# A change to a kernel

A Trainium2 kernel in raw Bass. Each change is traced through the code before it is run; then its result is given, and at the end why.

## The inputs

From the reference program:

~~~python
D_MODEL = 1024
BATCH = 1
SEQ = 256
DEPTH = 2
DEC_BATCH = 8
DEC_SEQ = 1
PAST_LEN = 2048
PAGE_SIZE = 128
TOK_WIDTH = 3 * D_MODEL // 4
MEM_WIDTH = D_MODEL // 4
MIX_WIDTH = TOK_WIDTH + MEM_WIDTH
MEM_HEADS = 4
MEM_HEAD_DIM = MEM_WIDTH // MEM_HEADS
N_MEM = 256
RWKV_HEAD_DIM = 64
RWKV_HEADS = TOK_WIDTH // RWKV_HEAD_DIM
RWKV_DECAY_RANK = 64
RWKV_A_RANK = 64
RWKV_GATE_RANK = 128
RWKV_GN_EPS = 64e-5
GLA_HEADS = 4
GLA_K_WIDTH = TOK_WIDTH // 2
GLA_DK = GLA_K_WIDTH // GLA_HEADS
GLA_DV = TOK_WIDTH // GLA_HEADS
GLA_GATE_RANK = 16
GLA_TAU = 16.0
GLA_CHUNK = 64
IN_COLS = 3 * TOK_WIDTH + MEM_WIDTH
N_GROUPS = 4
EXPERTS_PER_GROUP = 8
N_EXPERTS = N_GROUPS * EXPERTS_PER_GROUP
TOP_K_IN_GROUP = 2
EXPERT_FF = D_MODEL // 2
MOE_BLOCK = 128
N_RWKV_LAYERS = (DEPTH + 1) // 2
N_GLA_LAYERS = DEPTH // 2
NORM_EPS = 1e-6
kernel_name = 'hybrid_rwkv7_gla_memxattn_hmoe_step'
~~~

The reference program's inputs, by name, type and shape:

~~~text
x_prompt: float32 [1, 256, 1024]
x_sample: float32 [8, 1, 1024]
mem_prompt: float32 [1, 256, 1024]
state_rwkv_S: float32 [1, 8, 12, 64, 64]
state_rwkv_shift: float32 [1, 8, 1024]
state_gla_S: float32 [1, 8, 4, 96, 192]
cache_mem_k: float32 [2, 8, 256, 4, 64]
cache_mem_v: float32 [2, 8, 256, 4, 64]
norm_mix_g: float32 [2, 1024]
norm_ffn_g: float32 [2, 1024]
norm_mem_g: float32 [2, 1024]
norm_final_g: float32 [1024]
w_in: float32 [2, 1024, 2560]
w_out: float32 [2, 1024, 1024]
w_mem_kv: float32 [2, 1024, 512]
rw_mu: float32 [1, 6, 1024]
rw_w0: float32 [1, 768]
rw_w1: float32 [1, 1024, 64]
rw_w2: float32 [1, 64, 768]
rw_a0: float32 [1, 768]
rw_a1: float32 [1, 1024, 64]
rw_a2: float32 [1, 64, 768]
rw_g1: float32 [1, 1024, 128]
rw_g2: float32 [1, 128, 768]
rw_k_k: float32 [1, 768]
rw_k_a: float32 [1, 768]
rw_r_k: float32 [1, 12, 64]
rw_ln_g: float32 [1, 768]
rw_ln_b: float32 [1, 768]
gla_a1: float32 [1, 1024, 16]
gla_a2: float32 [1, 16, 384]
gla_ab: float32 [1, 384]
gla_norm_g: float32 [1, 192]
router_wg: float32 [2, 1024, 4]
router_bg: float32 [2, 4]
router_we: float32 [2, 1024, 32]
router_be: float32 [2, 32]
exp_w_up: float32 [2, 32, 1024, 1024]
exp_w_down: float32 [2, 32, 512, 1024]
~~~

## The kernel

This version passes the check below. Parts that the changes do not touch are left out, as marked.

~~~python
from contextlib import ExitStack
import numpy as np
import concourse.bass as bass
from concourse import mybir
ALU = mybir.AluOpType
ACT = mybir.ActivationFunctionType
F32 = mybir.dt.float32
I32 = mybir.dt.int32
U32 = mybir.dt.uint32
AXX = mybir.AxisListType.X
D = 1024
KT = D // 128
TP = 256
TS = 8
T = TP + TS
# ... lines 16 to 18 left out
C = 64
NCH = TP // C
PAIRS = TOK // 128
TILES = [(0, 128), (128, 128), (256, TS)]
# ... lines 23 to 28 stand in the diff
FF = 512
CAP = 32
STRIPS = 128 // CAP
SLOT = D // 128 * D + FF // 128 * D
# ... lines 33 to 68 left out
def c_ps_at(c, name, half):
    return 2 * ORDER.index((c, name)) + half + 1
def c_at(c, name, half):
    mine = [r for r in ORDER if ROUNDS[r[1]] == ROUNDS[name]]
    return 2 * mine.index((c, name)) + half + 1
# ... lines 74 to 77 left out
REST = {"pe": ("xg", "up", "down"), "act": ("tanh", "nat"), "dve": ("G", "xs", "q", "act", "actT")}
def rest_at(it, name):
    steps = next(v for v in REST.values() if name in v)
# ... lines 81 to 87 stand in the diff
rw1 r_pe1 r_act1 r_dve1 ryw1
stored out_stored
vec_in vecT_ps vecT masks lora_in chunk_in0 chunk_in1 chunk_in2 pj_ps pj_out shift_stored
mm_in mm_ss mm_rs memg_in memg_ps memg mm_T_ps mm_T mm_T1 kv_stored kv1_stored
# ... lines 92 to 94 left out
half_rs half_mixed dec_in dec_mul dec_sum dec_half dec_vec x_out act_chain dve_chain pool_chain""".split()
def build(nc, A, O, dbg=None):
    with ExitStack() as ctx:
        s = {n: ctx.enter_context(nc.semaphore(n)) for n in SEMS}
        def sb(name, cols, dt=F32, rows=128):
            return ctx.enter_context(nc.sbuf_tensor(name, [rows, cols], dt))
        WIDTHS = {"slot0": SLOT, "slot1": SLOT, "h": 3 * D, "hT": KT * T, "gain": D, "mixedT": (KT + 2) * T, "arena": 13600}
        over = {n: sb(n, w) for n, w in WIDTHS.items()}
# ... lines 103 to 107 left out
        wdn_third = [over[n][:, 0:2 * D].rearrange("p (k n) -> p k n", k=2) for n in ("hT", "mixedT")]
        down_unit = lambda sl, f: wdn[sl][:, f, :] if sl < THIRD else wdn_third[f // 2][:, f % 2, :]
        x = sb("x", 3 * D)[:, :].rearrange("p (t d) -> p t d", t=3)
        h = over["h"][:, :].rearrange("p (t d) -> p t d", t=3)
        hT = over["hT"][:, :].rearrange("p (k t) -> p k t", k=KT)
        gain = over["gain"]
        ident = sb("ident", 128)
        before = sb("before", 128)
        ones = sb("ones", 128)
        iota_rank = sb("iota_rank", CAP + RROWS)
        iota_e = sb("iota_e", NE)
        iota_g = sb("iota_g", NE)
        valid = sb("valid", 3)
        cst = sb("cst", 8)
        vecT = sb("vecT", 90)
        dm = sb("dm", 7 * C)[:, :].rearrange("p (m n) -> p m n", m=7)
        upto = sb("upto", 128)
        block64 = sb("block64", 128)
# ... lines 126 to 132 stand in the diff
        def carve(n):
            a = arena[:, pos[0]:pos[0] + n]
            pos[0] += n
# ... lines 136 to 138 left out
        st = carve(16)
        mm_st = arena[:, 1024 + 8:1024 + 16]
        wr = carve(KT * 36).rearrange("p (k n) -> p k n", k=KT)
        br = carve(36)
        lg = carve(3 * 36).rearrange("p (t n) -> p t n", t=3)
# ... lines 144 to 179 left out
        ps = [ctx.enter_context(nc.psum_tensor(f"bank{i}", [128, 512], F32)) for i in range(8)]
# ... lines 181 to 190 left out
        vrawg = arena[:, 13472:13600]
        AT = [AR + 128, 5408]
        att = []
        for at in AT:
# ... lines 195 to 286 left out
            def link(ins):
                n[0] += 1
                ins.then_inc(sem, 1)
                eng.wait_ge(sem, n[0])
            return link
        def load_up(sp, e, sl, l, sems):
            for u, sem in enumerate(sems):
                load_up_half(sp, e, sl, l, u, sem)
        def load_up_half(sp, e, sl, l, u, sem):
            ks = slice(u * KT // 2, (u + 1) * KT // 2)
            sp.dma_start(wup[sl][:, ks, :], A["exp_w_up"][l, bass.ds(e, 1)].rearrange("e (p k) n -> p (e k) n", p=128)[:, ks, :]).then_inc(sem, 16)
        def load_down(sp, e, sl, l, sem):
            w = A["exp_w_down"][l, bass.ds(e, 1)].rearrange("e (p k) n -> p (e k) n", p=128)
# ... lines 300 to 305 left out
        def _(sp):
# ... lines 307 to 315 left out
            def load_memory(l):
                sp.dma_start(att[l][0], A["mem_prompt"][0].rearrange("(m p) d -> p m d", p=128)).then_inc(s["mm_in"], 16)
            def load_cache(l, name, to, sem):
                for m in range(2):
                    sp.dma_start(to[:, m], A[name][l].rearrange("b (m p) h d -> m p b (h d)", p=128)[m]).then_inc(s[sem], 16)
            def load_w_mem(l):
                load_chunk(lambda b: [k3(b, KT)], [A["w_mem_kv"][l].rearrange("(k p) n -> p k n", p=128)])
            def load_w_in(l, n):
                c0, w = W_IN[l][n]
                load_chunk(lambda b: [k3(b[:, 0:KT * w], KT)], [A["w_in"][l].rearrange("(k p) n -> p k n", p=128)[:, :, c0:c0 + w]])
            for l in range(DEPTH):
# ... lines 327 to 332 stand in the diff
                    sp.dma_start(vraw[0:48, :], A["rw_mu"][0].rearrange("j (k c) -> (j k) c", c=128)).then_inc(s["vec_in"], 16)
                    for n, name in enumerate(("rw_w0", "rw_a0", "rw_k_k", "rw_k_a", "rw_r_k", "rw_ln_g", "rw_ln_b")):
                        v = A[name][0].rearrange("(k c) -> k c", c=128) if name != "rw_r_k" else A[name][0].rearrange("(k u) c -> k (u c)", u=2)
                        sp.dma_start(vraw[48 + 6 * n:54 + 6 * n, :], v).then_inc(s["vec_in"], 16)
                    sp.dma_start(gain[:, :], A["norm_mix_g"][0:1, :].broadcast_to([128, D])).then_inc(s["gain_loaded"], 16)
                    load_w_in(0, 0)
                    load_w_mem(1)
                def small_loads():
                    sp.dma_start(lw1, A["rw_w1"][0].rearrange("(k p) n -> p k n", p=128)).then_inc(s["lora_in"], 16)
                    sp.dma_start(la1, A["rw_a1"][0].rearrange("(k p) n -> p k n", p=128)).then_inc(s["lora_in"], 16)
                    sp.dma_start(lg1, A["rw_g1"][0].rearrange("(k p) n -> p k n", p=128)).then_inc(s["lora_in"], 16)
                    sp.dma_start(lw2[0:64, :], A["rw_w2"][0]).then_inc(s["lora_in"], 16)
                    sp.dma_start(la2[0:64, :], A["rw_a2"][0]).then_inc(s["lora_in"], 16)
                    sp.dma_start(lg2, A["rw_g2"][0]).then_inc(s["lora_in"], 16)
                if l == 1:
                    sp.wait_ge(s["x_new"], 3)
                    sp.dma_start(vraw1[0:4, 0:96], A["gla_ab"][0].rearrange("(k c) -> k c", c=96)).then_inc(s["vec_in"], 16)
                    sp.dma_start(ga1, A["gla_a1"][0].rearrange("(k p) n -> p k n", p=128)).then_inc(s["lora_in"], 16)
                    sp.dma_start(gN, A["gla_norm_g"][0:1, :].broadcast_to([128, 192])).then_inc(s["lora_in"], 16)
                    sp.dma_start(ga2[0:16, :], A["gla_a2"][0]).then_inc(s["lora_in"], 16)
# ... lines 353 to 359 left out
                if l == 0:
                    state = lambda a: a[0].rearrange("b (q u) i j -> u (b q) (i j)", u=2)
                    sp.wait_ge(s["pj_ps"], tiles_through(5))
                    for u in range(2):
                        sp.dma_start(wch[2][sample_rows[u], :], state(A["state_rwkv_S"])[u]).then_inc(s["dec_in"], 16)
# ... lines 365 to 373 left out
                sp.dma_start(gain[:, :], A["norm_ffn_g"][l:l + 1, :].broadcast_to([128, D])).then_inc(s["gain_loaded"], 16)
                sp.dma_start(wr[:, :, 0:4], A["router_wg"][l].rearrange("(k p) n -> p k n", p=128)).then_inc(s["router_w"], 16)
                sp.dma_start(wr[:, :, 4:36], A["router_we"][l].rearrange("(k p) n -> p k n", p=128)).then_inc(s["router_w"], 16)
                sp.dma_start(br[:, 0:4], A["router_bg"][l:l + 1, :].broadcast_to([128, 4])).then_inc(s["router_w"], 16)
                sp.dma_start(br[:, 4:36], A["router_be"][l:l + 1, :].broadcast_to([128, 32])).then_inc(s["router_w"], 16)
# ... lines 379 to 399 left out
                sp.wait_ge(s["norm_h"], 6 * (l + 1))
                next_gain = A["norm_mix_g"][1:2, :] if l == 0 else A["norm_final_g"].rearrange("(a d) -> a d", a=1)
                sp.dma_start(gain[:, :], next_gain.broadcast_to([128, D])).then_inc(s["gain_loaded"], 16)
# ... lines 403 to 435 left out
            for n, t in enumerate(ORDER_T):
                sp.wait_ge(s["norm_h"], 13 + n)
# ... lines 438 to 446 left out
        def _(pool):
# ... lines 448 to 479 left out
            pool.memset(cst[:, 1:2], 0.0).then_inc(s["consts"], 1)
            pool.wait_ge(s["consts"], 1)
# ... lines 482 to 485 left out
            def norm_scale(n):
                for pos, t in enumerate(ORDER_T):
                    m = TILES[t][1]
                    pool.wait_ge(s["norm_ss"], 3 * (n - 1) + pos + 1)
                    rsqrt(st[0:m, 8 + t:9 + t], st[0:m, t:t + 1], 1.0, m).then_inc(s["norm_rs"], 1)
            def mixer0():
# ... lines 492 to 494 left out
                pool.wait_ge(s["norm_h"], 3)
                pool.dma_start(shn[0:TS, :], A["state_rwkv_shift"][0]).then_inc(s["shift_in"], 16)
# ... lines 497 to 515 left out
                for n, v in enumerate((vr, vk, vv, vkk, vb, E2)):
                    if n == 2:
                        pool.wait_ge(s["pj_out"], 45)
# ... lines 519 to 539 left out
            def mixer1():
                pool.wait_ge(s["sat_out"], 2)
                pool.dma_start(gS[0:96, :, :, :].rearrange("p b h e -> p (b h) e"), A["state_gla_S"][0].rearrange("b h d e -> d (b h) e")).then_inc(s["gla_in"], 16)
# ... lines 543 to 548 left out
                def rms(cols):
                    rsqrt(grs[:, cols], gss[:, cols], 1.0 / 192).then_inc(s["g_rms"], 1)
# ... lines 551 to 557 left out
            def store_kv(l):
                kvn = att[l][3]
                pool.wait_ge(s["pj_out"], (2, 6)[l])
# ... lines 561 to 564 left out
                for strip in range(STRIPS):
                    pool.dma_start(dst[bass.ds(row, CAP), strip * DW:(strip + 1) * DW], ynat[strip * CAP:(strip + 1) * CAP, :]).then_inc(s_wr, 16)
            def gather_rows(src, index, k, s_done, buf):
                for t, (_, n) in enumerate(TILES):
# ... lines 569 to 574 stand in the diff
                with pool.If(more > 0):
                    with pool.Fori(0, NE) as e:
                        with pool.Fori(0, STEPS_REST) as b:
# ... lines 578 to 587 left out
                if l == 0:
                    select(1).then_inc(s["consts"], 1)
        NEEDS = {"X2": ("NT",), "X2T": ("NT",), "U1": ("X2T", "NT"), "X4": ("X2T",), "X4T": ("X2T",), "U2": ("X4T", "U1"), "X8T": ("X4T",),
                 "U3": ("X8T", "U2"), "W1": ("U3",), "RHS": ("Vn", "MT"), "S0": ("RHS", "U3"), "H1": ("S0", "W1"), "H2": ("H1",), "H3": ("H2",),
# ... lines 592 to 605 stand in the diff
                if tn[0] >= 2:
                    pe.wait_ge(s["pj_out"], tn[0] - 1)
                return ps[tn[0] % 2]
            def tile_done(last):
                tn[0] += 1
# ... lines 611 to 620 left out
            def product(w, m, rhs, kt=KT, rows=128, n=T):
# ... lines 622 to 625 left out
            def memory_T():
                mem = att[0][0]
                pe.wait_ge(s["mm_in"], 16)
                for k in range(KT):
                    for m in range(2):
                        last = pe.transpose(ps[2 + k // 2][:, 256 * (k % 2) + 128 * m:256 * (k % 2) + 128 * (m + 1)], mem[:, m, k * 128:(k + 1) * 128], ident[:, :])
# ... lines 632 to 639 left out
            def small_T():
                pe.wait_ge(s["consts"], 1)
                pe.wait_ge(s["vec_in"], 16 * 8)
                pe.transpose(ps[7][:, 0:90], vraw[0:90, :], ident[0:90, 0:90]).then_inc(s["vecT_ps"], 1)
                pe.wait_ge(s["memg"], 1)
# ... lines 645 to 647 left out
            def memory0():
# ... lines 649 to 654 left out
                pe.wait_ge(s["pj_out"], tn[0])
# ... lines 656 to 675 left out
            def gates1():
                base = tn[0]
                pe.wait_ge(s["lora_in"], 144)
                product(lambda k: ga1[:, k, :], 16, lambda k: hT[:, k, :])
                buf = k3(chunk_in()[:, 0:KT * 384], KT)
                for i in range(4):
                    product(lambda k: buf[:, k, 96 * i:96 * (i + 1)], 96, lambda k: hT[:, k, :])
# ... lines 683 to 686 left out
                yield
            def attention(l):
                mem, gmem, memT, kvn, kT, qT, qs, smx, snx, ssm, srs, sc_s, sp_s, spT = att[l]
# ... lines 690 to 696 stand in the diff
                pe.wait_ge(s["pj_out"], tn[0])
                if l == 0:
                    pe.wait_ge(s["vecT"], 1)
                for hd in range(4):
                    rows = slice(64 * (hd % 2), 64 * (hd % 2) + 64)
                    for t in range(2):
                        last = pe.matmul(ps[4 + hd][:, 256 * t:256 * (t + 1)], qT[rows, hd // 2, 128 * t:128 * (t + 1)], kT[rows, hd // 2, :],
                                         start=True, stop=True)
                    last.then_inc(s["sc_ps"], 1)
                for q in range(2):
                    last = pe.transpose(ps[3][0:TS, 128 * q:128 * (q + 1)], qT[:, q, TP:T], ident[:, :])
                last.then_inc(s["qn_ps"], 1)
                if l == 0:
# ... lines 710 to 713 left out
                    for k in range(KT):
                        last = pe.transpose(ps[3][:, 256 + TS * k:256 + TS * (k + 1)], shn[0:TS, 128 * k:128 * (k + 1)], ident[0:TS, 0:TS])
                    last.then_inc(s["shiftT_ps"], 1)
                for hd in range(4):
                    pe.wait_ge(s["sc_prob"], 4 * l + hd + 1)
                    for m in range(2):
                        for t in range(2):
                            last = pe.transpose(ps[4 + hd][:, 256 * m + 128 * t:256 * m + 128 * (t + 1)], P[:, hd, t, 128 * m:128 * (m + 1)], ident[:, :])
                    last.then_inc(s["pT_ps"], 1)
                for hd in range(4):
                    pe.wait_ge(s["pT"], 4 * l + hd + 1)
                    rows = slice(64 * (hd % 2), 64 * (hd % 2) + 64)
# ... lines 726 to 730 left out
                pe.wait_ge(s["consts"], l + 1)
                if l == 1:
                    other = gates1()
                    pe.wait_ge(s["vec_in"], 16 * 9)
                    pe.transpose(ps[3][0:96, 504:508], vraw1[0:4, 0:96], ident[0:4, 0:4]).then_inc(s["vecT_ps"], 1)
# ... lines 736 to 746 left out
                for m in range(2):
                    last = pe.transpose(ps[3][:, 32 * m:32 * (m + 1)], sp_s[0:32, 128 * m:128 * (m + 1)], ident[0:32, 0:32])
# ... lines 749 to 763 left out
                for n in range(4):
                    last = pe.transpose(ps[3][:, 128 * n:128 * (n + 1)], sat[l][:, 128 * n:128 * (n + 1)], ident[:, :])
                last.then_inc(s["satT_ps"], 1)
            begun = []
            def first_steps(n, ks=(KT - 2, KT - 1)):
                if len(begun) == n:
                    begun.append(k3(chunk_in(), KT))
                for k in ks:
                    last = pe.matmul(ps[(tn[0] + n) % 2][:, :], mixedT[:, k, 0:128], begun[n][:, k, :], start=(k == KT - 2), stop=(k == KT - 3))
                return last
            def output(l, then=lambda: None, steps=range(KT - 2)):
                buf = list(begun)
# ... lines 776 to 784 stand in the diff
                    c, m = TILES[t]
                    if t == 1:
                        transpose_h(2 * l + 2, 0)
                    for n in range(2):
                        if t == 0:
                            for k in steps:
                                last = pe.matmul(ps[tn[0] % 2][:, :], mixedT[:, k, c:c + m], buf[n][:, k, :], start=False, stop=(k == KT - 3))
                            tile_done(last)
# ... lines 793 to 798 stand in the diff
                                for j, rows in enumerate(SQ):
                                    last = pe.matmul(p[rows, 0:128], mixedT[:, k, c:c + m], buf[n][:, k, 128 * j:128 * (j + 1)],
                                                     start=(k == 0), stop=(k == KT - 1))
                        tile_done(last)
                        if t == 1 and n == 0:
                            logits(0)
# ... lines 805 to 812 stand in the diff
                    last = pe.matmul(ps[2 + q][:, 0:T], block64[:, :], src[:, q, :], start=True, stop=True)
                last.then_inc(s["sum_ps"], 1)
            def mixer0():
                def columns(xi, chunks, behind=lambda q: None):
# ... lines 817 to 828 left out
                for xi, (w, m) in enumerate(((lw1, 64), (la1, 64), (lg1, 128))):
                    pe.wait_ge(s["xj"], xi + 1)
                    product(lambda k: w[:, k, :], m, lambda k: blended(xi)[:, k, :])
                base = tn[0]
                def decay_and_rate(q):
                    if q == 0:
                        pe.wait_ge(s["pj_out"], base - 1)
# ... lines 836 to 847 left out
                def sample_vectors():
                    pe.wait_ge(s["dec_vec"], 1)
                    for n in range(6):
                        for u in range(2):
                            rows = slice(64 * u, 64 * u + 64)
# ... lines 853 to 859 left out
                def heads(term, u, q):
                    rows = slice(64 * u, 64 * u + 64)
# ... lines 862 to 880 left out
                pe.wait_ge(s["pj_out"], tn[0])
# ... lines 882 to 926 left out
            def mixer1():
# ... lines 928 to 953 left out
                pe.wait_ge(s["pj_out"], base + 13)
# ... lines 955 to 958 left out
                pe.wait_ge(s["pj_out"], base + 14)
# ... lines 960 to 996 left out
                pe.wait_ge(s["pj_out"], base + 18)
# ... lines 998 to 1028 left out
            def finish1():
# ... lines 1030 to 1034 left out
                for n in range(2):
                    pe.wait_ge(s["pj_out"], tn[0])
# ... lines 1037 to 1054 left out
                return last
            def down_f(slot_j, f, bank):
                for strip in range(STRIPS):
                    last = pe.matmul(ps[bank][strip * CAP:(strip + 1) * CAP, 0:DW], actT[:, f, :],
# ... lines 1059 to 1066 stand in the diff
                    memory0()
                attention(l)
                (mixer0, mixer1)[l]()
                (lambda: output(0, steps=range(3, KT - 2)), finish1)[l]()
                def rank(out, t, mats):
                    for n, (u, mat) in enumerate(mats):
                        mu = TILES[u][1]
# ... lines 1074 to 1086 left out
                def places_T(g):
                    pe.wait_ge(s["m_S4"], quads + g + 1)
                    for t, (c, m) in enumerate(TILES):
                        last = pe.transpose(ps[4][:, c:c + m], S4[0:m, t].rearrange("p j n -> p (j n)"), ident[0:m, 0:m])
                    last.then_inc(s["m_S4T_ps"], 1)
                def rows_sum(n, bank):
                    if n < SUMS - 1:
                        c = TILES[n // 2][0]
# ... lines 1095 to 1137 left out
                def quad(g, final=False):
                    at = [loads[1] + 32 * g, loads[0] + 32 * g + 16, loads[1] + 32 * g + 16, loads[0] + 32 * g + 32]
# ... lines 1140 to 1183 left out
        def _(act):
            link = chain(act, s["act_chain"])
            def norm_scale(n, t):
                _, m = TILES[t]
                pos = ORDER_T.index(t)
                if n == 1:
                    act.wait_ge(s["x_loaded"], 32)
                else:
                    act.wait_ge(s["x_out" if n % 2 == 0 else "x_new"], 3 * ((n - 2) // 2) + pos + 1)
# ... lines 1193 to 1201 stand in the diff
            def tanh_gate(bank, s_done):
                act.activation(ex, ps[bank][:, 0:FW], ACT.Tanh, scale=0.5).then_inc(s_done, 1)
            def nat_out(bank, s_done):
# ... lines 1205 to 1209 left out
            tn = [0]
            def out(dst, m, n=T, func=ACT.Copy, **kw):
                act.wait_ge(s["pj_ps"], tn[0] + 1)
                act.activation(dst, ps[tn[0] % 2][0:m, 0:n], func, **kw).then_inc(s["pj_out"], 1)
                tn[0] += 1
            def attention(l):
                mem, gmem, memT, kvn, kT, qT, qs, smx, snx, ssm, srs, sc_s, sp_s, spT = att[l]
                if l == 0:
                    act.wait_ge(s["memg"], 1)
                    for k in range(KT):
                        act.wait_ge(s["mm_T_ps"], k // 2 + 1)
                        act.activation(memT[:, k, :], ps[2 + k // 2][:, 256 * (k % 2):256 * (k % 2 + 1)], ACT.Identity, scale=mem_g[:, k:k + 1]).then_inc(s["mm_T"], 1)
# ... lines 1222 to 1225 left out
                    for t in ORDER_T:
# ... lines 1227 to 1253 left out
                act.copy(mixedT[:, m0:m0 + 2, 0:TP], ps[2][:, :].rearrange("p (a b) -> p a b", a=2)).then_inc(s["at_out"], 1)
# ... lines 1255 to 1277 left out
                for hp in range(2):
                    for u in range(2):
                        rows = slice(64 * u, 64 * u + 64)
# ... lines 1281 to 1283 left out
            def mixer0():
# ... lines 1285 to 1290 left out
                act.wait_ge(s["pj_out"], tn[0])
# ... lines 1292 to 1303 left out
                act.activation(E1, SC[:, :, 0:TP], ACT.Exp, scale=-DECAY).then_inc(s["t_act"], 1)
                r_and_gate(3)
                act.activation(E0, SC[:, :, 0:TP], ACT.Exp, scale=DECAY).then_inc(s["t_act"], 1)
                act.wait_ge(s["t_act"], 2)
                act.activation(E2[:, :, TP:T], vld[:, :, TP:T], ACT.Exp, scale=-DECAY, bias=cst[:, 7:8])
                act.activation(E2[:, :, 0:TP], vld[:, :, 0:TP], ACT.Exp, scale=-DECAY, bias=cst[:, 5:6]).then_inc(s["t_act"], 1)
# ... lines 1310 to 1321 left out
                for c, name in ORDER:
# ... lines 1323 to 1325 left out
                    if (c, name) == (NCH - 1, "Y"):
                        act.wait_ge(s["qn_ps"], 3)
                        for u in range(2):
                            rows = slice(64 * u, 64 * u + 64)
# ... lines 1330 to 1344 left out
            def mixer1():
# ... lines 1346 to 1353 left out
                act.activation(gdec[0:96], gl[0:96, :, TP:T], ACT.Exp).then_inc(s["t_act"], 1)
# ... lines 1355 to 1360 left out
                act.activation(ge[0:96, :, 0:TP], ge[0:96, :, 0:TP], ACT.Exp).then_inc(s["t_act"], 1)
# ... lines 1362 to 1368 left out
                for t in range(2):
                    act.wait_ge(s["g_ps"], 6 + t)
                    for v in range(2):
                        rows = slice(64 * v, 64 * v + 64)
                        last = act.copy(gkn[2 * t + v][rows, :], ps[2 + t][rows, 0:384])
                    last.then_inc(s["g_act"], 1)
                def gate(dst, sg, n):
                    act.wait_ge(s["pj_ps"], tn[0] + 1)
                    p = ps[tn[0] % 2][:, 0:n]
                    act.copy(dst, p)
                    act.activation(sg, p, ACT.Tanh, scale=0.5).then_inc(s["pj_out"], 1)
# ... lines 1380 to 1403 left out
                act.copy(mixedT[:, 0:6, TP:T], ps[6][:, 0:6 * TS].rearrange("p (k b) -> p k b", k=6)).then_inc(s["mixed"], 1)
                mixed_out(1, 19)
            for l in range(DEPTH):
                attention(l)
                (mixer0, mixer1)[l]()
                tn[0] += 6
                n = 2 * l + 2
                norm_scale(n, 0)
# ... lines 1412 to 1419 stand in the diff
                    act.activation(gt[:, t, 0:4], gt[:, t, 0:4], ACT.Exp)
                act.activation(gt[:, :, 4], gt[:, :, 4], ACT.Exp).then_inc(s["gate_e"], 1)
                def quad(g, first=False, final=False):
# ... lines 1423 to 1448 left out
            for t in ORDER_T:
                norm_scale(5, t)
        @block.vector
        def _(dve):
            link = chain(dve, s["dve_chain"])
            def norm(n, t):
                _, m = TILES[t]
                dve.wait_ge(s["gain_loaded"], 16 * n)
                dve.wait_ge(s["norm_rs"], 3 * (n - 1) + ORDER_T.index(t) + 1)
                dve.scalar_tensor_tensor(out=h[0:m, t, :], in0=x[0:m, t, :], scalar=st[0:m, 8 + t:9 + t], in1=gain[0:m, :],
                                         op0=ALU.mult, op1=ALU.mult).then_inc(s["norm_h"], 1)
            def route_start(l):
                link(dve.memset(lg, 0.0))
                link(dve.memset(g8, -BIG))
                link(dve.memset(R[:, :, NE:NE + 2], 0.0))
                dve.wait_ge(s["router_w"], 64 * (l + 1))
# ... lines 1465 to 1471 stand in the diff
                link(dve.tensor_copy(i8f[:, t, :], idx_u[:, t, :]))
                link(dve.tensor_scalar(tmp32[:, t, :], iota_g[:, :], i8f[:, t, 0:1], -1.0, ALU.is_equal, ALU.add))
                link(dve.scalar_tensor_tensor(out=em[:, t, :], in0=tmp32[:, t, :], scalar=BIG, in1=lg[:, t, 4:36], op0=ALU.mult, op1=ALU.add))
                link(dve.max(m8e[:, t, :], em[:, t, :]))
                link(dve.max_index(idx_u[:, t, :], m8e[:, t, :], em[:, t, :]))
                link(dve.tensor_copy(i8e[:, t, :], idx_u[:, t, :]))
                for k, a in enumerate((a1, a2)):
                    link(dve.tensor_scalar(a[:, t, :], iota_e[:, :], i8e[:, t, k:k + 1], valid[:, t:t + 1], ALU.is_equal, ALU.mult))
                dve.tensor_tensor(asum[:, t, :], a1[:, t, :], a2[:, t, :], ALU.add).then_inc(s["gates"], 1)
# ... lines 1481 to 1494 left out
            def gates(l):
                link(dve.tensor_tensor(gt[:, :, 0:4], lg[:, :, 0:4], m8[:, :, 0:1].broadcast_to([128, 3, 4]), ALU.subtract))
                dve.tensor_tensor(gt[:, :, 4:5], m8e[:, :, 1:2], m8e[:, :, 0:1], ALU.subtract).then_inc(s["logits"], 1)
# ... lines 1498 to 1500 left out
                for k, a in enumerate((a1, a2)):
# ... lines 1502 to 1519 left out
            def onehot(e, step, s_done):
                dve.tensor_tensor(G, iota_rank[:, bass.ds(CAP * step, CAP)].unsqueeze(1).broadcast_to([128, 3, CAP]),
                                  R[:, :, bass.ds(e, 1)].broadcast_to([128, 3, CAP]), ALU.is_equal).then_inc(s_done, 1)
# ... lines 1523 to 1531 left out
            def mark(ins, name, value):
                ins.then_inc(s[name], 1)
                dve.wait_ge(s[name], value)
# ... lines 1535 to 1542 left out
            def masks_():
# ... lines 1544 to 1548 left out
                for n, m in enumerate((mlow, mup, moff, moff, before, upto, ident)):
                    for u in range(2):
                        rows = slice(64 * u, 64 * u + 64)
                        dve.tensor_copy(dm[rows, n, :], m[rows, 64 * u:64 * u + 64])
                link(dve.memset(sq[:, 0:1], 0.0))
            def attention(l):
# ... lines 1555 to 1579 left out
                mark(dve.tensor_reduce(sc_s, KC.rearrange("p m b (h d) -> p (m b h) d", d=64), AXX, ALU.add), "s_score", l + 1)
                dve.wait_ge(s["sT_ps"], l + 1)
                link(dve.tensor_reduce(smx[0:32, 0:1], ps[3][0:32, 0:N_MEM], AXX, ALU.max))
                mark(dve.tensor_scalar(snx[0:32, 0:1], smx[0:32, 0:1], -0.125, None, ALU.mult), "s_max", l + 1)
                dve.wait_ge(s["s_exp"], l + 1)
                link(dve.reciprocal(srs[0:32, 0:1], ssm[0:32, 0:1]))
                mark(dve.tensor_scalar(sp_s[0:32, :], sp_s[0:32, :], srs[0:32, 0:1], None, ALU.mult), "s_prob", l + 1)
                if l == 1:
                    dve.wait_ge(s["sat_out"], 2)
            def output(l):
                done = FREE[0][-1] + FREE[1][-1] * l - 6
                route_start(l)
                for t in ORDER_T:
                    m = TILES[t][1]
                    for n in range(2):
# ... lines 1595 to 1600 left out
                        else:
                            for j, rows in enumerate(SQ):
                                cols = slice(512 * n + 128 * j, 512 * n + 128 * (j + 1))
                                last = dve.tensor_tensor(x[0:m, t, cols], p[rows, 0:128], x[0:m, t, cols], ALU.add)
                        last.then_inc(s["pj_out"], 1)
# ... lines 1606 to 1619 stand in the diff
                T0, T1, T2 = (a[:, 0:PAIRS, :] for a in TT)
                xx = TT[0]
                done = {3: 8, 4: 9, 5: 25}
                def blend(i, j):
                    if i in done:
                        dve.wait_ge(s["pj_ps"], done[i])
                    for k in range(KT):
                        last = dve.scalar_tensor_tensor(out=blended(i)[:, k, :], in0=xx[:, k, :], scalar=vecT[:, 8 * j + k:8 * j + k + 1], in1=hT[:, k, :],
# ... lines 1628 to 1634 left out
                dve.wait_ge(s["pj_out"], 25)
                link(dve.tensor_tensor(vkk, vk, vec(V_KK), ALU.mult))
                mark(dve.tensor_tensor(vL, vkk, vkk, ALU.mult), "t_dve", 1)
                blend(5, 3)
                pc = slice(0, TP)
                dve.wait_ge(s["pj_out"], 26)
# ... lines 1641 to 1646 left out
                mark(dve.tensor_tensor(vld[:, :, pc], SC[:, :, pc], vld[:, :, pc], ALU.subtract), "t_dve", 2)
# ... lines 1648 to 1651 left out
                dve.wait_ge(s["pj_out"], 27)
                link(dve.scalar_tensor_tensor(out=T0, in0=vb, scalar=-1.0, in1=vec(V_KA), op0=ALU.add, op1=ALU.mult))
                link(dve.scalar_tensor_tensor(out=vk, in0=T0, scalar=1.0, in1=vk, op0=ALU.add, op1=ALU.mult))
                dve.wait_ge(s["pj_out"], 38)
# ... lines 1656 to 1667 left out
                for q in range(PAIRS):
                    dve.wait_ge(s["pj_out"], 40 + q)
# ... lines 1670 to 1725 left out
            def mixer1():
# ... lines 1727 to 1732 left out
                dve.wait_ge(s["pj_out"], n + 9)
# ... lines 1734 to 1756 left out
                dve.tensor_copy(gqm[0:96].rearrange("p h b n -> p h (b n)")[:, :, 0:232:33], gq[0:96, :, TP:T]).then_inc(s["g_dve"], 1)
# ... lines 1758 to 1806 left out
                mark(squares(0), "t_dve", 14)
                new_state(2, 14)
                dve.wait_ge(s["g_act"], 3)
                mark(dve.tensor_tensor_reduce(sq[:, 0:192], goS, goS, 1.0, 0.0, ALU.mult, ALU.add, gss[:, 8:9]), "t_dve", 15)
                dve.wait_ge(s["pj_out"], n + 20)
                link(dve.tensor_scalar(gN, gN, 0.5, None, ALU.mult))
                gated(0)
                dve.wait_ge(s["g_rms"], 1)
                mark(scaled(0), "g_dve", 12)
                dve.wait_ge(s["g_rms"], 2)
                dve.wait_ge(s["pj_out"], n + 21)
                link(dve.scalar_tensor_tensor(out=gsS, in0=gsS, scalar=1.0, in1=grS, op0=ALU.add, op1=ALU.mult))
                link(dve.tensor_tensor(gsS, gsS, gN, ALU.mult))
                for rows in SQ:
                    last = dve.scalar_tensor_tensor(out=goS[rows, :], in0=goS[rows, :], scalar=grs[rows, 8:9], in1=gsS[rows, :], op0=ALU.mult, op1=ALU.mult)
                mark(last, "g_dve", 13)
                new_state(3, 16)
                mark(squares(1), "t_dve", 16)
                dve.wait_ge(s["pj_out"], n + 23)
                gated(1)
                dve.wait_ge(s["g_rms"], 3)
                mark(scaled(1), "g_dve", 15)
            def add_rows(gate, buf, t):
# ... lines 1830 to 1836 stand in the diff
                dve.tensor_scalar(mixedT[:, MEMT1_ROWS[k], 0:N_MEM], ps[2 + k // 2][:, 256 * (k % 2):256 * (k % 2 + 1)], mem_g[:, KT + k:KT + k + 1],
                                  None, ALU.mult).then_inc(s["mm_T1"], 1)
            for t in ORDER_T:
                norm(1, t)
            setup()
            masks_()
            for l in range(DEPTH):
# ... lines 1844 to 1847 left out
                dve.wait_ge(s["norm_h"], 6 * (l + 1))
# ... lines 1849 to 1857 left out
                def quad_places(g):
                    four = lambda a: a[:, :, bass.ds(4 * g, 4)].unsqueeze(3).broadcast_to([128, 3, 4, CAP])
                    for t in range(3):
                        hit = dve.tensor_tensor(S4[:, t], iota_rank[:, 0:CAP].unsqueeze(1).broadcast_to([128, 4, CAP]),
                                                R[:, t, bass.ds(4 * g, 4)].unsqueeze(2).broadcast_to([128, 4, CAP]), ALU.is_equal)
                    hit.then_inc(s["m_hit"], 1)
                    dve.wait_ge(s["m_hit"], quads + g + 1)
                    for t in range(3):
                        last = dve.tensor_tensor(S4[:, t], S4[:, t], gateW[:, t, bass.ds(4 * g, 4)].unsqueeze(2).broadcast_to([128, 4, CAP]), ALU.mult)
# ... lines 1867 to 1933 left out
                for n, b in LAST_SUMS:
# ... lines 1935 to 1937 left out
                    if n in (1, 4, 3):
                        dve.wait_ge(s["m_add"], done)
                        dve.nop().then_inc(s["x_new"], 1)
# ... lines 1941 to 1945 left out
def kernel(**inputs):
# ... lines 1947 to 1949 left out
    arrays, A, O = {}, {}, {}
    for name, v in inputs.items():
        a = np.ascontiguousarray(v)
        arrays[f"in_{name}"] = a
        A[name] = nc.dram_tensor(f"in_{name}", a.shape, mybir.dt.from_np(a.dtype), kind="ExternalInput").ap()
    for name, shape in _OUTS:
        O[name] = nc.dram_tensor(f"out_{name}", shape, F32, kind="ExternalOutput").ap()
# ... lines 1957 to 1959 left out
~~~

## The check

Each version is built for the chip and then run in the instruction-level simulator with its race detector on. The run must end, and the outputs must be finite and agree with the reference within bounds. A version can fail by a data race, a semaphore race, a deadlock, NaN or inf, wrong values, a read of memory that it has not written, or a refusal by the build. The simulator fills memory that was never written with NaN and refuses most reads of bytes that still belong to an earlier tile.

## Change 1, to the kernel above

~~~diff
--- before.py
+++ after.py
@@ -23,6 +23,10 @@
 DEPTH = 2
 ORDER_T = (0, 2, 1)
 H_BANKS = [(2, 3), (0, 1), (4,)]
+def copies_before(n):
+    return HT[3] * (n - 1) - (n - 1) // 2
+def h_banks(n, t):
+    return H_BANKS[0] if t == 1 and n % 2 == 0 else H_BANKS[t]
 HT = [0, 2, 3, 5]
 NE = 32
 GROUPS = 4
@@ -81,7 +85,7 @@
     return len(steps) * it + steps.index(name)
 T_MIXED = 9
 OUT_STORES = [2, 4]
-SEMS = """consts x_loaded x_new norm_ss norm_rs g_rms norm_h hT_ps hT gain_loaded router_w
+SEMS = """consts x_loaded x_new norm_ss norm_rs g_rms norm_h hT_ps hT hT_half gain_loaded router_w router_g
 logit_ps logits gate_e gates rank_ps flag
 wupa0 wupa1 wupa2 wupb0 wupb1 wupb2 wdn0 wdn1 wdn2 m_up m_down m_G m_xg_ps m_xs h_zero m_tanh m_q m_act m_actT m_nat m_nat_dve m_hit m_S4 m_S4T_ps m_S4T m_add_ps m_add
 rgath0 rgath1 rcomb0 rcomb1 rw0 r_pe0 r_act0 r_dve0 ryw0
@@ -126,7 +130,7 @@
         kvn1 = sb("kvn1", 2 * 2 * MEMW)[:, :].rearrange("p (m n) -> p m n", m=2)
         mixedT = over["mixedT"][:, :].rearrange("p (k t) -> p k t", t=T)
         nvec = sb("nvec", 12)
-        mem_g = sb("mem_g", DEPTH * KT)
+        mem_g = sb("mem_g", 2 * DEPTH * KT)
         mem_rs = sb("mem_rs", 2)
         arena = over["arena"]
         pos = [0]
@@ -327,6 +331,7 @@
                 if l == 0:
                     load_memory(0)
                     sp.dma_start(vrawg[0:DEPTH * KT, :], A["norm_mem_g"].rearrange("l (k c) -> (l k) c", c=128)).then_inc(s["memg_in"], 16)
+                    sp.dma_start(vrawg[DEPTH * KT:2 * DEPTH * KT, :], A["norm_ffn_g"].rearrange("l (k c) -> (l k) c", c=128)).then_inc(s["memg_in"], 16)
                     load_w_mem(0)
                     sp.dma_start(x[:, 0:2, :], A["x_prompt"][0].rearrange("(t p) d -> p t d", p=128)).then_inc(s["x_loaded"], 16)
                     sp.dma_start(x[0:TS, 2, :], A["x_sample"].rearrange("b q d -> (b q) d")).then_inc(s["x_loaded"], 16)
@@ -569,6 +574,9 @@
                     pool.indirect_dma_start(buf[0:n, t, :], None, src, bass.IndirectOffsetOnAxis(ap=index[0:n, 2 * t + k:2 * t + k + 1], axis=0)).then_inc(s_done, 16)
             for l in range(DEPTH):
                 (mixer0, mixer1)[l]()
+                pool.wait_ge(s["memg"], 1)
+                pool.wait_ge(s["router_w"], 64 * (l + 1))
+                pool.tensor_tensor(wr, wr, mem_g[:, KT * (DEPTH + l):KT * (DEPTH + l + 1)].unsqueeze(2).broadcast_to([128, KT, 36]), ALU.mult).then_inc(s["router_g"], 1)
                 norm_scale(2 * l + 2)
                 pool.wait_ge(s["flag"], l + 1)
                 more = pool.value_load(flag_i[0:1, 0:1], min_val=0, max_val=1)
@@ -592,14 +600,22 @@
                  "Y": ("H3", "PT", "QT"), "Z": ("H3", "Bn", "Kn")}
         @block.tensor
         def _(pe):
-            def transpose_h(n, t):
+            def transpose_h(n, t, part=None):
                 pos = ORDER_T.index(t)
                 c, m = TILES[t]
-                pe.wait_ge(s["norm_h"], 3 * (n - 1) + pos + 1)
-                for u, b in enumerate(H_BANKS[t]):
+                if n % 2:
+                    pe.wait_ge(s["norm_h"], 3 * (n - 1) + pos + 1)
+                elif part == 0:
+                    pe.wait_ge(s["pj_out"], tn[0])
+                else:
+                    pe.wait_ge(s["x_out"], 3 * (n // 2 - 1) + pos + 1)
+                rows = h if n % 2 else x
+                for u, b in enumerate(h_banks(n, t)):
+                    if part not in (None, u):
+                        continue
                     per = KT // len(H_BANKS[t])
                     for k in range(per):
-                        last = pe.transpose(ps[b][:, m * k:m * (k + 1)], h[0:m, t, (per * u + k) * 128:(per * u + k + 1) * 128], ident[0:m, 0:m])
+                        last = pe.transpose(ps[b][:, m * k:m * (k + 1)], rows[0:m, t, (per * u + k) * 128:(per * u + k + 1) * 128], ident[0:m, 0:m])
                     last.then_inc(s["hT_ps"], 1)
             tn = [0]
             def bank():
@@ -690,7 +706,7 @@
                 pe.wait_ge(s["kT"], l + 1)
                 for t in ORDER_T:
                     transpose_h(2 * l + 1, t)
-                pe.wait_ge(s["hT"], HT[3] * (2 * l + 1))
+                pe.wait_ge(s["hT"], copies_before(2 * l + 2))
                 w = k3(chunk_in()[:, 0:KT * 256], KT)
                 for q in range(2):
                     product(lambda k: w[:, k, 128 * q:128 * (q + 1)], 128, lambda k: hT[:, k, :])
@@ -776,9 +792,11 @@
                 begun.clear()
                 def logits(t):
                     c, m = TILES[t]
-                    pe.wait_ge(s["hT"], HT[3] * (2 * l + 1) + HT[ORDER_T.index(t) + 1])
-                    pe.wait_ge(s["router_w"], 64 * (l + 1))
+                    pe.wait_ge(s["hT"], copies_before(2 * l + 2) + HT[ORDER_T.index(t) + 1] - (1 if t == 1 else 0))
+                    pe.wait_ge(s["router_g"], l + 1)
                     for k in range(KT):
+                        if (t, k) == (1, KT // 2):
+                            pe.wait_ge(s["hT_half"], l + 1)
                         last = pe.matmul(ps[5 + t][0:m, 0:36], hT[:, k, c:c + m], wr[:, k, :], start=(k == 0), stop=(k == KT - 1))
                     last.then_inc(s["logit_ps"], 1)
                 for t in ORDER_T:
@@ -793,6 +811,9 @@
                             continue
                         p = bank()
                         for k in range(KT):
+                            if (t, n, k) == (1, 1, KT // 2):
+                                logits(2)
+                                transpose_h(2 * l + 2, 1, 0)
                             if t < 2:
                                 last = pe.matmul(p[:, :], mixedT[:, k, c:c + m], buf[n][:, k, :], start=(k == 0), stop=(k == KT - 1))
                             else:
@@ -805,8 +826,7 @@
                             transpose_h(2 * l + 2, 2)
                     if t == 0:
                         then()
-                logits(2)
-                transpose_h(2 * l + 2, 1)
+                transpose_h(2 * l + 2, 1, 1)
                 logits(1)
             def head_sums(src, n):
                 for q in range(PAIRS):
@@ -1059,8 +1079,9 @@
                                      down_unit(slot_j, f)[:, strip * DW:(strip + 1) * DW], start=(f == 0), stop=(f == FF // 128 - 1))
                 return last
             pe.wait_ge(s["pool_chain"], 2)
-            pe.wait_ge(s["memg_in"], 16)
-            pe.transpose(ps[6][:, 0:DEPTH * KT], vrawg[0:DEPTH * KT, :], ident[0:DEPTH * KT, 0:DEPTH * KT]).then_inc(s["memg_ps"], 1)
+            pe.wait_ge(s["memg_in"], 32)
+            G_ROWS = 2 * DEPTH * KT
+            pe.transpose(ps[6][:, 0:G_ROWS], vrawg[0:G_ROWS, :], ident[0:G_ROWS, 0:G_ROWS]).then_inc(s["memg_ps"], 1)
             memory_T()
             for l in range(DEPTH):
                 if l == 0:
@@ -1193,9 +1214,11 @@
                 if (n, t) == (2, 2):
                     act.wait_ge(s["h_zero"], 1)
                 act.activation(h[0:m, t, :], x[0:m, t, :], ACT.Square, scale=D ** -0.5, accum_out=st[0:m, t:t + 1]).then_inc(s["norm_ss"], 1)
-            def copy_hT(n, t):
+            def copy_hT(n, t, parts=(0, 1)):
                 c, m = TILES[t]
-                for u, b in enumerate(H_BANKS[t]):
+                for u, b in enumerate(h_banks(n, t)):
+                    if u not in parts:
+                        continue
                     per = KT // len(H_BANKS[t])
                     act.wait_ge(s["hT_ps"], HT[3] * (n - 1) + HT[ORDER_T.index(t)] + u + 1)
                     act.copy(hT[:, per * u:per * (u + 1), c:c + m], ps[b][:, 0:per * m].rearrange("p (k n) -> p k n", k=per)).then_inc(s["hT"], 1)
@@ -1412,8 +1435,8 @@
                 norm_scale(n, 2)
                 copy_hT(n, 0)
                 copy_hT(n, 2)
+                copy_hT(n, 1, (0,))
                 norm_scale(n, 1)
-                copy_hT(n, 1)
                 base = NE * l
                 act.wait_ge(s["logits"], l + 1)
                 for t in range(3):
@@ -1465,7 +1488,8 @@
             def route_tile(l, t):
                 m = TILES[t][1]
                 dve.wait_ge(s["logit_ps"], 3 * l + ORDER_T.index(t) + 1)
-                link(dve.tensor_tensor(lg[0:m, t, :], ps[5 + t][0:m, 0:36], br[0:m, :], ALU.add))
+                dve.wait_ge(s["norm_rs"], 3 * (2 * l + 1) + ORDER_T.index(t) + 1)
+                link(dve.scalar_tensor_tensor(out=lg[0:m, t, :], in0=ps[5 + t][0:m, 0:36], scalar=st[0:m, 8 + t:9 + t], in1=br[0:m, :], op0=ALU.mult, op1=ALU.add))
                 link(dve.tensor_copy(g8[:, t, 0:4], lg[:, t, 0:4]))
                 link(dve.max(m8[:, t, :], g8[:, t, :]))
                 link(dve.max_index(idx_u[:, t, :], m8[:, t, :], g8[:, t, :]))
@@ -1606,14 +1630,16 @@
                         dve.wait_ge(s["pj_out"], done)
                         if (t, n) == (1, 0):
                             route_tile(l, 0)
+                            route_tile(l, 2)
                     mark(dve.memset(sq[:, 0:1], 0.0), "x_out", 3 * l + ORDER_T.index(t) + 1)
                     if t == 2:
                         dve.wait_ge(s["h_zero"], 1)
                         norm(2 * l + 2, 0)
                         norm(2 * l + 2, 2)
+                dve.wait_ge(s["hT_ps"], HT[3] * (2 * l + 2))
+                dve.tensor_copy(hT[:, KT // 2:KT, TILES[1][0]:TP], ps[h_banks(2, 1)[1]][:, :].rearrange("p (k n) -> p k n", n=128)).then_inc(s["hT_half"], 1)
+                route_tile(l, 1)
                 norm(2 * l + 2, 1)
-                route_tile(l, 2)
-                route_tile(l, 1)
             vec = lambda at: vecT[:, at:at + PAIRS].unsqueeze(2).broadcast_to([128, PAIRS, T])
             V_KK, V_KA, V_RK, V_LG, V_LB = 60, 66, 72, 78, 84
             def mixer0():
@@ -1830,7 +1856,7 @@
                 m = TILES[t][1]
                 return dve.scalar_tensor_tensor(out=x[0:m, t, :], in0=buf[0:m, t, :], scalar=gate(t, m), in1=x[0:m, t, :], op0=ALU.mult, op1=ALU.add)
             dve.wait_ge(s["memg_ps"], 1)
-            mark(dve.tensor_copy(mem_g[:, :], ps[6][:, 0:DEPTH * KT]), "memg", 1)
+            mark(dve.tensor_copy(mem_g[:, :], ps[6][:, 0:2 * DEPTH * KT]), "memg", 1)
             dve.wait_ge(s["consts"], 1)
             for k in range(KT):
                 dve.wait_ge(s["mm_T"], 2 * (k // 2) + 2)
~~~

### Trace

1. Hunks in order.
- `copies_before(n)` and `h_banks(n, t)`: even norms put tile 1 in banks (2, 3).
- Semaphores `hT_half` and `router_g` are added.
- `mem_g` grows from 16 to 32 columns.
- SP loads `norm_ffn_g` into `vrawg[16:32]`, on `memg_in`.
- Pool multiplies `wr` in place by the ffn gain, then increments `router_g`.
- `transpose_h` reads x for even n, with an optional half.
- PE waits on `hT` are recounted, and `logits` waits on `router_g` and `hT_half`.
- `logits(2)` and half 0 of tile 1 move into the middle of projection (1, 1).
- The setup transpose takes 32 rows.
- ACT copies only half 0 of tile 1 for even n, before `norm_scale(n, 1)`.
- DVE scales logits by `st[8+t]`, copies the other half, routes tile 2 earlier, and runs `norm(.., 1)` last.
- The `mem_g` copy takes 32 columns.

2. Algebra. The old logits were (x·rs·g)ᵀ against W, plus br. The new hT holds raw x, `wr` holds g·W, and `scalar=st[0:m, 8 + t:9 + t]` applies rs before adding `br`. rs is per row and the logit rows are tokens, so the factor comes out of the contraction exactly. `wr[p, k, :]` is feature k·128+p. Transposing `vrawg` row 16+8l+k gives column 16+8l+k of `mem_g`, and the slice `KT * (DEPTH + l)` starts at 16 for l=0 and 24 for l=1. The broadcast is [128, 8, 36], the same as `wr`. Values agree apart from rounding.

3. Who writes the new gain? Two SP DMAs each add 16 to `memg_in`; PE waits for 32, the full total of both, so no partial count can pass. Rows 0:32 are covered by them. PE writes `ps[6][:, 0:32]`, DVE copies `0:2 * DEPTH * KT`, and `memg` reaches 1. Pool's `wait_ge(s["memg"], 1)` covers its read. `memory_T` uses banks 2 to 5, so bank 6 is free of it. `mem_g` is its own tensor, so later arena reuse does not touch it.

4. Pool's in-place `wr`. The four router DMAs add 64 per layer, and Pool waits 64·(l+1), the full total. Operands are all SBUF, legal for this engine. PE waits `router_g >= l + 1`. Could Pool wait for a load that needs Pool's own norm scale? In the printed SP stream the router loads directly follow the `norm_ffn_g` gain load with no wait between. DVE's `norm(2l+2, 0)`, which comes before tile 1, needs that gain anyway. The waits before that gain load are partly left out, but norm 2l+2 already depended on them. Reload in layer 1 follows layer 0's logits through the whole MoE. No cycle appears.

5. hT counts. Layer 0: norm 1 gives 5, norm 2 gives 4 on ACT. `copies_before(2)` = 5, `copies_before(4)` = 15−1 = 14 = 5+4+5. Logits in layer 0 wait for 5+2=7, then 5+3=8, then 5+5−1=9. Layer 1 waits for 16, 17 and 18, where norm 4 begins at 14 and adds 2, 1, 1. All agree. `hT_ps` still gets 5 per norm: tile 1 of norm 2 gives 9 then 10, and DVE waits `HT[3] * (2 * l + 2)` = 10, or 20 in layer 1. ACT half 0 waits 5+3+0+1 = 9. Agreed.

6. Does half 0 read finished x? At (t, n, k) = (1, 1, 4), `tn[0]` counts tiles through (1, 0), as `tile_done` for (1, 1) has not run. `pe.wait_ge(s["pj_out"], tn[0])` thus means DVE's add into `x[:, 1, 0:512]` is complete. Half 0 transposes columns 0:512. DVE then writes only 512:1024, disjoint. Half 1 waits `x_out` 3·(n//2−1)+3: 3 in layer 0, 6 in layer 1, matching the `3 * l + ORDER_T.index(t) + 1` mark, which follows the wait on the last add. Tiles 0 and 2 use positions 1 and 2 the same way.

7. Banks. Tile 0's transposes fill 2 and 3, copied by ACT. Before half 0 writes bank 2, PE has passed `logits(0)`, whose wait of 7 covers both copies. Bank 3 is covered too. Projection (1, 1) is accumulating in bank 0 or 1; the inserted products go to bank 7 and bank 2, so their start flags clear no bits of the open group: the Trainium skill's PSUM page limits `first_mm` to the bank and quadrants written. ACT reads bank 2 while PE writes bank 3, and DVE reads bank 3 after `hT_ps` 10 while PE goes to bank 6. There is no shared bank.

8. Is bank 7 free earlier than before? `logits(2)` now runs half a projection sooner. PE has already finished (1, 0) over k = 0 to 7 of `mixedT`, so mixer results that feed it are evacuated. Mixer readers of bank 7 lie partly in omitted lines, and nothing printed reads it this late.

9. Engine order, layer 0.
- DVE: adds for tiles 0 and 2, norms 0 and 2, add (1, 0), routes 0 and 2, add (1, 1), `x_out` 3, half copy, route 1, norm 1.
- PE: project (1, 0), `logits(0)`, transpose tile 2, half of (1, 1), `logits(2)`, half 0, rest of (1, 1), half 1, `logits(1)`.
- Would route 2 block PE? It needs `logit_ps` 2, which needs `hT` 8. ACT's copy of tile 2 needs `x_out` 2 and `h_zero` through `norm_scale(n, 2)`, and PE's transpose. Half 0 then needs only add (1, 0), which precedes the routes on DVE.
- ACT's half 0 copy waits `hT_ps` 9, available before `x_out` 3; `norm_scale(n, 1)` follows.
- Route 1 waits `norm_rs` 6, from Pool after ACT's square. Neither waits on route 1. Both layers follow the same chain, with no cycle.

10. PE no longer waits `norm_h` for even norms. What orders MoE reads of h? DVE still has `dve.wait_ge(s["norm_h"], 6 * (l + 1))` after `output`, and norm 1 increments it last. One-hots issued after that carry the order to PE through their semaphore. `next_gain` waits for the same count, so gain is not overwritten while norm 1 reads it.

11. `hT_half`: DVE writes `hT[:, 4:8, 128:256]`, ACT writes `hT[:, 0:4, 128:256]`; disjoint. `logits(1)` waits 9 on `hT` before k=0 and `hT_half` l+1 at k=4. The copy shape is 4×128 = 512, one bank. The blends, earlier readers of hT, are on DVE ahead of `x_out`; PE's own reads precede its transposes. The SP waits before down weights enter the hT buffer are left out; any that follow the last logits still suffice, as PE read after both halves.

12. `scalar_tensor_tensor` has one PSUM tensor, one SBUF tensor and an SBUF scalar, legal on VectorE. `st` is covered by `norm_rs` 3·(2l+1)+pos+1, the same count that `norm` uses. Routing temporaries are indexed by t, so moving tile 2 forward mixes nothing.

13. Weighing: no fault closes. The riskiest new access is the half 0 transpose of x while its row is still being updated, closed by `pe.wait_ge(s["pj_out"], tn[0])` and disjoint columns. Next come h reads by PE after its `norm_h` waits vanished, ordered through DVE's remaining wait. The residue is in omitted waits on `hT` or bank 7. The forecast is a pass.

Verdict before the run: it passes the check (chance of passing: 85 in 100).

### Result

The version passed the check. It also gave the right result on a Trainium2 chip.

## Why change 1 passed

A near version failed with a semaphore race:

~~~text
SemaphoreRace: DVE (I-7560) increments semaphore 108:hT from 9 to 10 and is not ordered after PE (I-3112)'s wait for it >= 9, which can be met by Activation (I-6295) (incremented it to 9) and also by this update: on hardware the wait may pass after either.
~~~

From that version to this one:

~~~diff
--- before.py
+++ after.py
@@ -24,4 +24,6 @@
 ORDER_T = (0, 2, 1)
 H_BANKS = [(2, 3), (0, 1), (4,)]
+def copies_before(n):
+    return HT[3] * (n - 1) - (n - 1) // 2
 def h_banks(n, t):
     return H_BANKS[0] if t == 1 and n % 2 == 0 else H_BANKS[t]
@@ -84,5 +86,5 @@
 T_MIXED = 9
 OUT_STORES = [2, 4]
-SEMS = """consts x_loaded x_new norm_ss norm_rs g_rms norm_h hT_ps hT gain_loaded router_w router_g
+SEMS = """consts x_loaded x_new norm_ss norm_rs g_rms norm_h hT_ps hT hT_half gain_loaded router_w router_g
 logit_ps logits gate_e gates rank_ps flag
 wupa0 wupa1 wupa2 wupb0 wupb1 wupb2 wdn0 wdn1 wdn2 m_up m_down m_G m_xg_ps m_xs h_zero m_tanh m_q m_act m_actT m_nat m_nat_dve m_hit m_S4 m_S4T_ps m_S4T m_add_ps m_add
@@ -705,5 +707,5 @@
                 for t in ORDER_T:
                     transpose_h(2 * l + 1, t)
-                pe.wait_ge(s["hT"], HT[3] * (2 * l + 1))
+                pe.wait_ge(s["hT"], copies_before(2 * l + 2))
                 w = k3(chunk_in()[:, 0:KT * 256], KT)
                 for q in range(2):
@@ -791,10 +793,9 @@
                 def logits(t):
                     c, m = TILES[t]
-                    at = HT[3] * (2 * l + 1) + HT[ORDER_T.index(t) + 1]
-                    pe.wait_ge(s["hT"], at - 1 if t == 1 else at)
+                    pe.wait_ge(s["hT"], copies_before(2 * l + 2) + HT[ORDER_T.index(t) + 1] - (1 if t == 1 else 0))
                     pe.wait_ge(s["router_g"], l + 1)
                     for k in range(KT):
                         if (t, k) == (1, KT // 2):
-                            pe.wait_ge(s["hT"], at)
+                            pe.wait_ge(s["hT_half"], l + 1)
                         last = pe.matmul(ps[5 + t][0:m, 0:36], hT[:, k, c:c + m], wr[:, k, :], start=(k == 0), stop=(k == KT - 1))
                     last.then_inc(s["logit_ps"], 1)
@@ -1637,5 +1638,5 @@
                         norm(2 * l + 2, 2)
                 dve.wait_ge(s["hT_ps"], HT[3] * (2 * l + 2))
-                dve.tensor_copy(hT[:, KT // 2:KT, TILES[1][0]:TP], ps[h_banks(2, 1)[1]][:, :].rearrange("p (k n) -> p k n", n=128)).then_inc(s["hT"], 1)
+                dve.tensor_copy(hT[:, KT // 2:KT, TILES[1][0]:TP], ps[h_banks(2, 1)[1]][:, :].rearrange("p (k n) -> p k n", n=128)).then_inc(s["hT_half"], 1)
                 route_tile(l, 1)
                 norm(2 * l + 2, 1)
~~~

The easiest place to break was tile 1's split copy. ACT copies half 0 into `hT[:, 0:4, 128:256]` after `hT_ps` 9, and DVE copies half 1 after `hT_ps` 10. No printed wait orders one copy after the other.

In the near version both copies incremented `hT`. In layer 0 the count stands at 8 before them, and PE waits for 9 before reading k = 0 to 3. The message names this: DVE's update "from 9 to 10" is not ordered after PE's wait for >= 9, which ACT or DVE can meet. If DVE arrived first, PE could read half 0 before ACT wrote it.

Here DVE's copy ends in `.then_inc(s["hT_half"], 1)`, and PE waits `pe.wait_ge(s["hT_half"], l + 1)` at k = 4. Every printed `hT` increment is now ACT's, in its queue order, so 9 means ACT's half 0 has landed. `copies_before` drops the DVE copy from the totals: 5 and 14, with last logits waits of 9 and 18.

The deciding rule comes from the message: a wait must not be reachable by an increment that it does not count and that is ordered neither after the wait nor after the increments it counts. The Trainium skill's PSUM page adds that engine-attached updates fire on completion. The near version on a chip: not run.

The trace in hindsight. Steps 5 and 11 decided it. Step 5 recounts the `hT` waits: 7, 8, 9, then 16, 17, 18. Step 11 gives each half its own wait. Neither says outright that an unordered DVE increment must not be able to meet the wait for 9, which is the danger the near version shows; step 13 ranked the x read first instead.



Steps 4, 8 and 11 rest partly on left-out lines (earlier SP waits, mixer readers of bank 7, loads into the hT buffer), and step 10 infers the order through the one-hots. The simulator pass settles these doubts for the checker; the chip gave the right result in its run.

To carry over. When a copy that one engine made is split between two engines that no wait orders, check that an intermediate wait on their count cannot be met by the other engine's increment. If it can, a separate semaphore, with every later total recounted, closes it.
